# A change to a kernel

A Trainium2 kernel in Tile for eight cores. Each change is traced through the code before it is run; then its result is given, and at the end why.

## The inputs

From the reference program:

~~~python
D_MODEL = 1024
BATCH = 1
SEQ = 256
DEPTH = 2
CHUNK = 64
HEAD_DIM = 64
A_HEADS = 8
A_WIDTH = A_HEADS * HEAD_DIM
A_LEFT_CHUNKS = 8
A_BAND = (A_LEFT_CHUNKS + 1) * CHUNK
REL_CLIP = 256
POOL_WINDOWS = (2, 4, 8, 16)
POOL_GROUPS = 4
POOL_GROUP_DIM = 128
B_WIDTH = POOL_GROUPS * POOL_GROUP_DIM
C_HEADS = 4
C_QK_WIDTH = C_HEADS * 2 * HEAD_DIM
C_V_DIM = 2 * HEAD_DIM
C_WIDTH = C_HEADS * C_V_DIM
Q_BLOCK = 128
ROPE_THETA = 500000.0
ROPE_DIM = HEAD_DIM // 4
N_BRANCH = 3
IN_SIZES = [A_WIDTH] * 3 + [B_WIDTH] + [C_QK_WIDTH] * 2 + [C_WIDTH] + [D_MODEL] * N_BRANCH
D_IN = sum(IN_SIZES)
N_EXPERTS = 64
TOP_K = 8
N_GROUPS = 8
TOPK_GROUPS = 4
EXPERT_DIM = 256
ROUTED_SCALE = 2.5
DISPATCH_BLOCK = 128
DN_ALPHA = (2 * DEPTH) ** 0.25
DN_BETA = (8 * DEPTH) ** -0.25
LN_EPS = 1e-5
RMS_EPS = 1e-5
kernel_name = "hybrid_chunk_causal_moe_trunk"
_drawn_inputs = setup_float32
def setup_float32(seed: int = 0) -> dict:
    key = jax.random.key(0)
    ks = jax.random.split(key, 24)
    L, D, E, F = DEPTH, D_MODEL, N_EXPERTS, EXPERT_DIM
    def nrm(k, shape, scale):
        return jax.random.normal(k, shape, jnp.float32) * scale
    return {
        "x": nrm(ks[0], (BATCH, SEQ, D), 1.0),
        "w_in": nrm(ks[1], (L, D, D_IN), D ** -0.5),
        "rel_bias": nrm(ks[2], (L, A_HEADS, 2 * REL_CLIP + 1), 0.2),
        "pool_w": nrm(ks[3], (L, POOL_GROUPS, POOL_GROUP_DIM, POOL_GROUP_DIM), POOL_GROUP_DIM ** -0.5),
        "pool_scale": 1.0 + nrm(ks[4], (L, B_WIDTH), 0.05),
        "lambda_q1": nrm(ks[5], (L, HEAD_DIM), 0.1),
        "lambda_k1": nrm(ks[6], (L, HEAD_DIM), 0.1),
        "lambda_q2": nrm(ks[7], (L, HEAD_DIM), 0.1),
        "lambda_k2": nrm(ks[8], (L, HEAD_DIM), 0.1),
        "subln_g": 1.0 + nrm(ks[9], (L, C_V_DIM), 0.05),
        "w_branch_a": nrm(ks[10], (L, A_WIDTH, D), A_WIDTH ** -0.5),
        "w_branch_b": nrm(ks[11], (L, B_WIDTH, D), B_WIDTH ** -0.5),
        "w_branch_c": nrm(ks[12], (L, C_WIDTH, D), C_WIDTH ** -0.5),
        "w_out": nrm(ks[13], (L, D, D), D ** -0.5 * DN_BETA),
        "ln1_g": 1.0 + nrm(ks[14], (L, D), 0.05),
        "ln1_b": nrm(ks[15], (L, D), 0.02),
        "router_w": nrm(ks[16], (L, D, E), D ** -0.5),
        "router_bias": nrm(ks[17], (L, E), 0.01),
        "expert_w_gate_up": nrm(ks[18], (L, E, D, 2 * F), D ** -0.5),
        "expert_w_down": nrm(ks[19], (L, E, F, D), F ** -0.5 * DN_BETA),
        "shared_w_gate_up": nrm(ks[20], (L, D, 2 * F), D ** -0.5),
        "shared_w_down": nrm(ks[21], (L, F, D), F ** -0.5 * DN_BETA),
        "ln2_g": 1.0 + nrm(ks[22], (L, D), 0.05),
        "ln2_b": nrm(ks[23], (L, D), 0.02),
    }
def setup_float32(seed=0):
    import zlib
    import numpy as np
    out = dict(_drawn_inputs(seed))
    spreads = {}
    factors = {}
    for name, (base, spread) in spreads.items():
        noise = np.random.default_rng([zlib.crc32(name.encode()), seed]).standard_normal(out[name].shape)
        drawn = base * np.exp(spread * noise) if base else spread * noise
        out[name] = __import__('jax').numpy.asarray(drawn.astype(out[name].dtype))
    for name, factor in factors.items():
        out[name] = (out[name] * factor).astype(out[name].dtype)
    return out
def setup_inputs():
    return {k: jnp.asarray(v).astype(jnp.bfloat16) for k, v in setup_float32(0).items()}
~~~

## The kernel

This version passes the check below. Parts that the changes do not touch are left out, as marked.

~~~python
import numpy as np
import concourse.bass as bass
from concourse import mybir
BF = mybir.dt.bfloat16
F16 = mybir.dt.float16
F32 = mybir.dt.float32
ALU = mybir.AluOpType
ACT = mybir.ActivationFunctionType
AX = mybir.AxisListType
ALL = ("core_a", "core_b", "hbm")
GROUPS = [list(range(8))]
ALPHA = 4 ** 0.25
NEG = -60000.0
def input_shard_spec():
    return {
        "rel_bias": (None, ALL, None),
        "pool_w": (None, ("core_a", "core_b"), None, "hbm"),
        "pool_scale": (None, ALL),
        "w_branch_a": (None, None, ALL),
        "w_branch_b": (None, None, ALL),
        "w_branch_c": (None, None, ALL),
        "expert_w_gate_up": (None, ALL, None, None),
        "expert_w_down": (None, ALL, None, None),
        "shared_w_down": (None, ALL, None),
    }
def _tables():
    p = np.arange(128)
    ident = np.eye(128)
    perm = np.zeros((128, 128))
    cos = np.ones((128, 256))
# ... lines 31 to 52 left out
    iota = np.ones((128, 1)) * (np.arange(64) + 1)[None, :]
    common = np.concatenate([ident, perm, cos, sin, mrow, q2, blk, sel4, tri, np.ones((128, 128)), iota], 1)
    t = np.arange(256)
    per = []
    for r in range(8):
# ... lines 58 to 65 left out
        per.append(np.concatenate([cos[:, q], sin[:, q], mask, m], 1))
    return common.astype(np.float16), np.stack(per).astype(np.float16)
def kernel(tc, ins, outs):
    import contextlib
    with contextlib.ExitStack() as st:
        st.enter_context(tc.manual_schedule())
        _Kernel(tc, ins, outs, st).run()
class _Kernel:
    def __init__(self, tc, ins, outs, st):
        self.tc, self.ins, self.outs, self.nc = tc, ins, outs, tc.nc
        self.pool = st.enter_context(tc.sbuf_pool(name="sb", bufs=1))
        self.wp = st.enter_context(tc.sbuf_pool(name="wp", bufs=1))
        self.ep = st.enter_context(tc.sbuf_pool(name="ep", bufs=8))
        self.wk = st.enter_context(tc.sbuf_pool(name="wk", bufs=1))
        self.psum = st.enter_context(tc.psum_pool(name="ps", bufs=8))
        self.hist = []
        self.gate = None
    def bank(self, name, dt=F32):
        return self.psum.tile([128, 512 if dt == F32 else 1024], dt, tag="b", name=name)
    def after(self, inst, prev, why):
        self.tc.add_manual_dep(inst, prev.name, mybir.DependencyInfo(mybir.DependencyClass.Sync, mybir.DependencyReason.DATA), reason=why)
    def load(self, out, in_, depth=3):
        d = self.nc.sync.dma_start(out=out, in_=in_).ins
        if self.gate is not None:
            self.after(d, self.gate, "exchange first")
            self.gate = None
        if depth and len(self.hist) >= depth:
            self.after(d, self.hist[-depth], "few weight loads in flight")
        self.hist.append(d)
    def load_wz(self, l, depth):
        wz = self.wp.tile([128, 8, 1088], BF, name="wz", tag="wz")
        src = self.ins["w_in"][l].rearrange("(k p) c -> p k c", p=128)
        pid, hd = self.pid, self.hd
        for base, mul, w, o in (
            (2560, hd * 128, 128, 256), (2048, hd * 128, 128, 128),
            (0, pid * 64, 64, 0), (512, pid * 64, 64, 64),
            (3072, hd * 128, 128, 448), (1024, pid * 64, 64, 384), (1536, hd * 128, 128, 576),
            (3584, pid * 128, 128, 704), (4608, pid * 128, 128, 832), (5632, pid * 128, 128, 960),
        ):
            self.load(wz[:, :, o:o + w], src[:, :, bass.ds(mul + base, w)], depth)
        return wz
    def load_mixer_a(self, l, depth):
        wp, ins, load = self.wp, self.ins, self.load
        d = {}
        G = d["G"] = wp.tile([128, 2, 256], BF, name="G", tag="G")
        rb = ins["rel_bias"][l, 0]
        for i in range(2):
            load(G[:, i, :], bass.AP(tensor=rb.tensor, offset=rb.offset + 1 + 128 * i, ap=[[1, 128], [1, 256]]), depth)
        pw = d["pw"] = wp.tile([128, 64], BF, name="pw", tag="pw")
        load(pw[:], ins["pool_w"][l, 0], depth)
        psc = d["psc"] = wp.tile([128, 1], BF, name="psc", tag="psc")
        load(psc[64:128, :], ins["pool_scale"][l].rearrange("(d o) -> d o", o=1), depth)
        sg = d["sg"] = wp.tile([128, 1], BF, name="sg", tag="sg")
        load(sg[:], ins["subln_g"][l].rearrange("(d o) -> d o", o=1), depth)
        return d
    def load_mixer_b(self, l, d, depth):
        wp, ins, load = self.wp, self.ins, self.load
        wab = d["wab"] = wp.tile([128, 8, 128], BF, name="wab", tag="wab")
        wc = d["wc"] = wp.tile([128, 4, 128], BF, name="wc", tag="wc")
        load(wab[0:64], ins["w_branch_a"][l].rearrange("(r p) c -> p r c", p=64), depth)
        load(wab[64:128], ins["w_branch_b"][l].rearrange("(r p) c -> p r c", p=64), depth)
        load(wc[:], ins["w_branch_c"][l].rearrange("(r p) c -> p r c", p=128), depth)
    def load_wo(self, l, d, part, depth):
        if part == 0:
            d["wo"] = self.wp.tile([128, 8, 1024], BF, name="wo", tag="wo")
        s = self.ins["w_out"][l].rearrange("(r p) c -> p r c", p=128)
        self.load(d["wo"][:, 2 * part:2 * part + 2, :], s[:, 2 * part:2 * part + 2, :], depth)
    def load_router(self, l, d, depth):
        wp, ins, load = self.wp, self.ins, self.load
        rw = d["rw"] = wp.tile([128, 8, 64], BF, name="rw", tag="rw")
        load(rw[:], ins["router_w"][l].rearrange("(k p) c -> p k c", p=128), depth)
        rbb = d["rbb"] = wp.tile([32, 64], BF, name="rbb", tag="rbb")
        load(rbb[:], ins["router_bias"][l].partition_broadcast(32), depth)
    def load_shared(self, l, d, depth):
        wp, ins, load = self.wp, self.ins, self.load
        wsg = d["wsg"] = wp.tile([128, 8, 64], BF, name="wsg", tag="wsg")
        ssrc = ins["shared_w_gate_up"][l].rearrange("(k p) c -> p k c", p=128)
        for u in range(2):
            load(wsg[:, :, 32 * u:32 * u + 32], ssrc[:, :, bass.ds(self.pid * 32 + 256 * u, 32)], depth)
        wsd = d["wsd"] = wp.tile([32, 1024], BF, name="wsd", tag="wsd")
        load(wsd[:], ins["shared_w_down"][l], depth)
    def load_expert(self, l, e, depth=3):
        gu = self.ep.tile([128, 8, 512], BF, name="gu", tag="gu")
        s = self.ins["expert_w_gate_up"][l, e].rearrange("(k p) c -> p k c", p=128)
        for h in range(2):
            self.load(gu[:, 4 * h:4 * h + 4, :], s[:, 4 * h:4 * h + 4, :], depth)
        dn = self.ep.tile([128, 2, 1024], BF, name="dn", tag="dn")
        self.load(dn[:], self.ins["expert_w_down"][l, e].rearrange("(k p) c -> p k c", p=128), depth)
        return gu, dn
    def layer_norm(self, t32, l, which, outs):
        nc, wk, V, mm = self.nc, self.wk, self.nc.vector, self.nc.tensor.matmul
        st6 = wk.tile([128, 6], F32, name="st6", tag="st6")
        V.bn_stats(st6[:], t32[:])
        mv = wk.tile([128, 2], F32, name="mv", tag="mv")
# ... lines 160 to 163 left out
        tot = wk.tile([128, 2], F32, name="tot", tag="tot")
        V.tensor_copy(tot[:], pm[:, 0:2])
        nvar = wk.tile([128, 1], F32, name="nvar", tag="nvar")
        V.scalar_tensor_tensor(out=nvar[:], in0=tot[:, 0:1], scalar=tot[:, 0:1], in1=tot[:, 1:2], op0=ALU.mult, op1=ALU.subtract)
        rstd = wk.tile([128, 1], F32, name="rstd", tag="rstd")
        V.tensor_scalar(out=rstd[:], in0=nvar[:], scalar1=-1.0, scalar2=1e-5, op0=ALU.mult, op1=ALU.add)
        nc.gpsimd.tensor_tensor(out=rstd[:], in0=rstd[:], in1=self.mhalf[:], op=ALU.pow)
        u = wk.tile([128, 256], F32, name="u", tag="u")
        V.scalar_tensor_tensor(out=u[:], in0=t32[:], scalar=tot[:, 0:1], in1=self.lnb[:, l, 2 * which, :], op0=ALU.subtract, op1=ALU.mult)
        for o in outs:
            V.scalar_tensor_tensor(out=o[:], in0=u[:], scalar=rstd[:], in1=self.lnb[:, l, 2 * which + 1, :], op0=ALU.mult, op1=ALU.add)
    def collective(self, outs, sems=1):
        return self.tc.collective(replica_groups=GROUPS, shared_outs=outs, sems=sems)
    def run(self):
        nc, tc, ins, pool, wk, bank = self.nc, self.tc, self.ins, self.pool, self.wk, self.bank
        V, S, mm = nc.vector, nc.scalar, nc.tensor.matmul
        pid = self.pid = nc.partition_id()
        half = self.half = pid % 2
        self.hd = pid // 2
        import ml_dtypes
        common, per = _tables()
        common_d = nc.inline_tensor(common, name="common_tab")
        per_d = nc.inline_tensor(per, name="per_tab")
        identb_d = nc.inline_tensor(np.eye(128).astype(ml_dtypes.bfloat16), name="identb_tab")
        n1 = 128 + 128 + 256 + 256 + 192
        xf = ins["x"][0]
        xin = [wk.tile([128, 1024], BF, name=f"xin{i}", tag="ysl", bufs=2) for i in range(2)]
        identb = pool.tile([128, 128], BF, name="identb")
        tab = pool.tile([128, common.shape[1]], F16, name="tab")
        ptab = pool.tile([128, per.shape[2]], F16, name="ptab")
        xres0 = pool.tile([128, 256], BF, name="xres0")
        lamin = pool.tile([128, 4, 2, 64], BF, name="lamin")
        lnp = wk.tile([4, 2, 4, 256], BF, name="lnp", tag="ysb")
        S.dma_start(out=identb[:], in_=identb_d[:, :])
        nc.sync.dma_start(out=xin[0][:], in_=xf[0:128, :])
        S.dma_start(out=xin[1][:], in_=xf[128:256, :])
        S.dma_start(out=tab[:, 0:n1], in_=common_d[:, 0:n1])
        wz = self.load_wz(0, 0)
        nc.sync.dma_start(out=ptab[:], in_=per_d[bass.ds(pid, 1)].rearrange("o p c -> (o p) c"))
        mix = self.load_mixer_a(0, 0)
        for n, k in enumerate(("lambda_q1", "lambda_k1", "lambda_q2", "lambda_k2")):
            nc.sync.dma_start(out=lamin[:, n].rearrange("p l d -> p (l d)"), in_=ins[k].rearrange("l d -> (l d)").partition_broadcast(128))
        nc.sync.dma_start(out=tab[:, n1:], in_=common_d[:, n1:])
        self.load_mixer_b(0, mix, 0)
        for n, k in enumerate(("ln1_g", "ln1_b", "ln2_g", "ln2_b")):
            nc.sync.dma_start(out=lnp[:, :, n, :], in_=ins[k].rearrange("l (j f) -> j l f", j=4))
        for j in range(4):
            nc.sync.dma_start(out=xres0[32 * j:32 * j + 32, :], in_=xf[bass.ds(pid * 32, 32), j * 256:(j + 1) * 256])
        for part in range(4):
            self.load_wo(0, mix, part, 3)
        self.load_router(0, mix, 3)
        self.load_shared(0, mix, 3)
        experts = [self.load_expert(0, e) for e in range(8)]
        o = 0
        cut = {}
        for nm, w in (("ident", 128), ("perm", 128), ("cos", 256), ("sin", 256), ("mrow", 192), ("q2", 128), ("blk", 128), ("sel4", 128), ("tri", 128), ("ones", 128), ("iota", 64)):
            cut[nm] = tab[:, o:o + w]
            o += w
        ident = cut["ident"]
        cosq, sinq, maskc, mg = ptab[:, 0:128], ptab[:, 128:256], ptab[:, 256:512], ptab[:, 512:1024]
        mhalf = self.mhalf = pool.tile([128, 1], F32, name="mhalf")
        V.memset(mhalf[:], -0.5)
        xTc = wk.tile([128, 8, 256], BF, name="xT0", tag="xc")
        for i in range(2):
            pt = bank("pt", BF)
            for c in range(8):
                nc.tensor.transpose(pt[:, c * 128:(c + 1) * 128], xin[i][:, c * 128:(c + 1) * 128], identb[:])
            for a in range(2):
                (V.tensor_copy if a else S.copy)(
                    xTc[:, 4 * a:4 * a + 4, 128 * i:128 * i + 128],
                    pt[:, 512 * a:512 * a + 512].rearrange("p (c t) -> p c t", c=4))
        lnb = self.lnb = pool.tile([128, 2, 4, 256], BF, name="lnb")
        lamv = pool.tile([128, 2], F32, name="lamv")
        ident32 = pool.tile([128, 128], F32, name="ident32")
        blk32 = self.blk32 = pool.tile([128, 128], F32, name="blk32")
        sel4b = pool.tile([4, 128], BF, name="sel4b")
        LAM0 = [0.8 - 0.6 * float(np.exp(-0.3 * l)) for l in range(2)]
        def setup_lambda():
            lp = wk.tile([128, 2, 2, 64], F32, name="lp", tag="th", bufs=2)
            V.tensor_mul(lp[:], lamin[:, 0:4:2], lamin[:, 1:4:2])
            ls = pool.tile([128, 2, 2], F32, name="ls")
            V.tensor_reduce(out=ls[:], in_=lp[:], axis=AX.X, op=ALU.add)
            le = pool.tile([128, 2, 2], F32, name="le")
            S.activation(le[:], ls[:], ACT.Exp)
            V.tensor_sub(lamv[:], le[:, 0, :], le[:, 1, :])
            for l in range(2):
                V.tensor_scalar_add(lamv[:, l:l + 1], lamv[:, l:l + 1], LAM0[l])
        def setup_params():
            V.tensor_copy(ident32[:], ident)
            V.tensor_copy(blk32[:], cut["blk"])
            V.tensor_copy(sel4b[:], cut["sel4"][0:4, :])
            for l in range(2):
                for a in range(2):
                    pb = bank("pb")
                    mm(pb[:], lhsT=sel4b[:], rhs=lnp[:, l, 2 * a:2 * a + 2, :], start=True, stop=True)
                    S.copy(lnb[:, l, 2 * a:2 * a + 2, :].rearrange("p a f -> p (a f)"), pb[:])
        slot_q = lambda c: (c % 2) * 4 + c // 2
        xres = xres0
        xT = None
        for l in range(2):
            if l == 0:
                moving = lambda c: xTc[:, c, :]
                mine_q = lambda c: xTc[:, c, bass.ds(half * 128, 128)]
                r3 = lambda ap: ap
            else:
                moving = lambda c: xT[:, :, slot_q(c), :]
                mine_q = lambda c: xT[:, bass.ds(half * 4, 4), slot_q(c), :]
                r3 = lambda ap: ap.rearrange("p (r t) -> p r t", t=32)
                xTc = wk.tile([128, 8, 256], F16, name="xTc", tag="xc")
                for a in range(2):
                    (V.tensor_copy if a else nc.gpsimd.tensor_copy)(xTc[:].rearrange("p (j a) (r t) -> p a r j t", a=2, r=8)[:, a], xT[:, :, 4 * a:4 * a + 4, :])
            Y = wk.tile([128, 8, 384], F16, name="Y", tag="rx", bufs=2)
            with self.collective([Y[:]]) as cc:
                mt = wk.tile([128, 4096], F16, name="mt", tag="mt")
# ... lines 278 to 281 left out
                msg = wk.tile([128, 384], F16, name="msg", tag="msg")
                bkc, bq, bqk = bank("bkc"), bank("bq"), bank("bqk")
                for k in range(8):
                    mm(r3(bkc[:, 0:256]), lhsT=wz[:, k, 256:384], rhs=moving(k), start=k == 0, stop=k == 7)
                for k in range(8):
                    mm(r3(bq[:, 0:128]), lhsT=wz[:, k, 128:256], rhs=mine_q(k), start=k == 0, stop=k == 7)
                kc = wk.tile([128, 256], F16, name="kc", tag="kc")
                S.copy(kc[:], bkc[:, 0:256])
                qc = wk.tile([128, 128], F16, name="qc", tag="qc")
                S.mul(qc[:], bq[:, 0:128], 0.125)
                for k in range(8):
                    mm(r3(bqk[:, 0:256]), lhsT=wz[:, k, 0:128], rhs=moving(k), start=k == 0, stop=k == 7)
                mm(bkc[:, 256:512], lhsT=cut["perm"], rhs=kc[:], start=True, stop=True)
                mm(bq[:, 128:256], lhsT=cut["perm"], rhs=qc[:], start=True, stop=True)
                kr = wk.tile([128, 256], F16, name="kr", tag="kr")
                k1 = wk.tile([128, 256], F16, name="k1", tag="k1")
                qr = wk.tile([128, 128], F16, name="qr", tag="qr")
                q1 = wk.tile([128, 128], F16, name="q1", tag="q1")
                V.tensor_mul(kr[:], kc[:], cut["cos"])
                V.tensor_mul(qr[:], qc[:], cosq)
                qa = wk.tile([64, 256], F16, name="qa", tag="qa")
                S.mul(qa[:], bqk[0:64, 0:256], 0.125)
                ka = wk.tile([64, 256], F16, name="ka", tag="ka")
                S.copy(ka[:], bqk[64:128, 0:256])
                V.tensor_mul(k1[:], bkc[:, 256:512], cut["sin"])
                V.tensor_add(kr[:], kr[:], k1[:])
                V.tensor_mul(q1[:], bq[:, 128:256], sinq)
                V.tensor_add(qr[:], qr[:], q1[:])
                for i in range(2):
                    bv = bank("bv")
                    for k in range(8):
                        mm(bv[:, 0:320], lhsT=xTc[:, k, 128 * i:128 * i + 128], rhs=wz[:, k, 384:704], start=k == 0, stop=k == 7)
                    S.copy(vt[:, i, :], bv[:, 0:320])
                G = mix["G"]
                sC = [bank(f"sC{c}") for c in range(2)]
                for c in range(2):
                    dst = sC[c][:, 0:256]
                    mm(dst, lhsT=qr[64 * c:64 * c + 64, :], rhs=kr[64 * c:64 * c + 64, :], start=True, stop=False)
                    mm(dst, lhsT=ident, rhs=maskc, start=False, stop=True)
                sA = bank("sA")
                for i in range(2):
# ... lines 323 to 325 left out
                    lo = 256 - n
                    mm(dst, lhsT=ident, rhs=G[:, i, lo:256][:, ::-1], start=False, stop=False)
                    mm(sA[:, 256 * i + n - 64:256 * i + n], lhsT=cut["mrow"][0:1, 0:128], rhs=cut["mrow"][0:1, 128:192], start=False, stop=True)
                pmx = bank("pmx")
# ... lines 330 to 333 left out
                nmx = wk.tile([128, 4], F32, name="nmx", tag="nmx")
                sm = wk.tile([128, 4], F32, name="sm", tag="sm")
                rs = wk.tile([128, 4], F32, name="rs", tag="rs")
# ... lines 337 to 345 left out
                at = wk.tile([128, 256], F16, name="at", tag="at")
# ... lines 347 to 350 left out
                mx = wk.tile([128, 256], F16, name="mx", tag="mx")
                S.copy(mx[:], pmx[:, 0:256])
                def gates(b):
                    bg = bank("bg")
                    for k in range(8):
                        mm(r3(bg[:, 0:256]), lhsT=wz[:, k, 704 + 128 * b:832 + 128 * b], rhs=moving(k), start=k == 0, stop=k == 7)
                    return lambda: S.activation(gt[:, b, :], bg[:, 0:256], ACT.Tanh, scale=0.5)
# ... lines 358 to 374 left out
                jk = wk.tile([128, 128], F16, name="jk", tag="jk")
                ms = wk.tile([128, 1], F32, name="ms", tag="ms")
# ... lines 377 to 379 left out
                sg32 = wk.tile([128, 1], F32, name="sg32", tag="sg32")
                V.tensor_scalar_mul(sg32[:], mix["sg"][:], 1.0 - LAM0[l])
                psc32 = wk.tile([128, 1], F32, name="psc32", tag="psc32")
                V.tensor_copy(psc32[64:128, :], mix["psc"][64:128, :])
                V.tensor_scalar_mul(msg[64:128, 0:256], pyb[64:128, 0:256], psc32[64:128, :])
                on = wk.tile([128, 128], F16, name="on", tag="on")
# ... lines 386 to 397 left out
                xa = wk.tile([128, 256], F32, name="xa", tag="xa")
                V.tensor_scalar_mul(xa[:], xres[:], ALPHA)
                cc.wait_inc(cc.sems[0], inc, acquire=[Y[:]])
            M = wk.tile([128, 8, 32], F16, name="M", tag="M", bufs=1)
            with self.collective([M[:]]) as cc:
# ... lines 403 to 412 left out
                mg_ = wk.tile([128, 256], F16, name="mgd", tag="mgd")
                V.tensor_add(mg_[:], ma[:, 0, :], ma[:, 2, :])
                inc = cc.remote_dma_broadcast_einops(M[:], mg_[:], remote_sem=cc.sems[0], rearrange="R p (S t) -> S p R t")
                rw32 = wk.tile([128, 8, 64], F32, name="rw32", tag="rw32")
                nc.gpsimd.tensor_copy(rw32[:], mix["rw"][:])
                cc.wait_inc(cc.sems[0], inc, acquire=[M[:]])
            x1t = wk.tile([128, 2, 1024], F16, name="x1t", tag="rx", bufs=2)
            wtok = wk.tile([128, 2, 8], F16, name="wtok", tag="wtok")
            with self.collective([x1t[:], wtok[:]], sems=2) as cc:
# ... lines 422 to 425 left out
                t1 = wk.tile([128, 256], F32, name="t1", tag="t")
                V.scalar_tensor_tensor(out=t1[:], in0=bh[:, 0:256], scalar=0.5, in1=xa[:], op0=ALU.mult, op1=ALU.add)
                x1 = wk.tile([128, 256], F32, name="x1", tag="x1")
                self.layer_norm(t1, l, 0, [x1])
                x1h = wk.tile([128, 256], F16, name="x1h", tag="x16")
# ... lines 431 to 435 left out
                x32 = wk.tile([128, 256], F32, name="x32", tag="x32")
# ... lines 437 to 443 left out
                sc = wk.tile([32, 64], F32, name="sc", tag="sc")
# ... lines 445 to 447 left out
                ch = wk.tile([32, 64], F32, name="ch", tag="ch")
                V.tensor_add(ch[:], sc[:], mix["rbb"][:])
                g8 = wk.tile([32, 8, 8], F32, name="g8", tag="g8")
                for g in range(8):
                    V.max(out=g8[:, g, :], in_=ch[:, 8 * g:8 * g + 8])
                gs = wk.tile([32, 8], F32, name="gs", tag="gs")
                V.tensor_add(gs[:], g8[:, :, 0], g8[:, :, 1])
                gm = wk.tile([32, 8], F32, name="gm", tag="gm")
                V.max(out=gm[:], in_=gs[:])
                pen = wk.tile([32, 8], F32, name="pen", tag="pen")
                V.tensor_scalar(out=pen[:], in0=gs[:], scalar1=gm[:, 3:4], scalar2=1.0, op0=ALU.is_ge, op1=ALU.subtract)
                mk = wk.tile([32, 64], F32, name="mk", tag="mk")
                V.scalar_tensor_tensor(out=mk[:].rearrange("p (g e) -> p g e", g=8), in0=pen[:].unsqueeze(2).to_broadcast([32, 8, 8]), scalar=1e30,
                                       in1=ch[:].rearrange("p (g e) -> p g e", g=8), op0=ALU.mult, op1=ALU.add)
                t8 = wk.tile([32, 8], F32, name="t8", tag="t8")
                V.max(out=t8[:], in_=mk[:])
                ws = wk.tile([32, 64], F32, name="ws", tag="ws")
                wsum = wk.tile([32, 1], F32, name="wsum", tag="wsum")
                V.scalar_tensor_tensor(out=ws[:], in0=mk[:], scalar=t8[:, 7:8], in1=sc[:], op0=ALU.is_ge, op1=ALU.mult, accum_out=wsum[:])
                V.reciprocal(wsum[:], wsum[:])
                w16 = wk.tile([32, 64], F16, name="w16", tag="w16")
                V.tensor_scalar(out=w16[:], in0=ws[:], scalar1=wsum[:], scalar2=1.25, op0=ALU.mult, op1=ALU.mult)
                totw = 0
                for i in range(2):
                    totw += cc.remote_dma_broadcast_einops(wtok[:, i, :], w16[i::2, :], remote_sem=cc.sems[1], rearrange="R t (S e) -> S (R t) e")
                cc.wait_inc(cc.sems[0], tot, acquire=[x1t[:]])
                cc.wait_inc(cc.sems[1], totw, acquire=[wtok[:]])
            yr = wk.tile([128, 8, 256], F16, name="yr", tag="rx", bufs=2)
            with self.collective([yr[:]]) as cc:
                xTs = wk.tile([128, 8, 2, 128], F16, name="xTs", tag="xc")
                for i in range(2):
                    pt = bank("pt", F16)
                    for c in range(8):
                        nc.tensor.transpose(pt[:, c * 128:(c + 1) * 128], x1t[:, i, c * 128:(c + 1) * 128], ident)
                    S.copy(xTs[:, :, i, :], pt[:].rearrange("p (c t) -> p c t", c=8))
                mov1 = lambda c: xTs[:, c].rearrange("p i t -> p (i t)")
                msk = wk.tile([128, 2, 8], F16, name="msk", tag="msk")
                V.tensor_single_scalar(out=msk[:], in_=wtok[:], scalar=0.0, op=ALU.is_gt)
                w32 = wk.tile([128, 2, 8], F32, name="w32", tag="w32")
                nc.gpsimd.tensor_copy(w32[:], wtok[:])
                bp = bank("bp")
                mm(bp[:, 0:8], lhsT=cut["tri"], rhs=msk[:, 0, :], start=True, stop=True)
# ... lines 490 to 493 left out
                posm = wk.tile([128, 2, 8], F32, name="posm", tag="posm")
# ... lines 495 to 497 left out
                for c in range(8):
                    mm(bs[0:64, 0:256], lhsT=mix["wsg"][:, c, :], rhs=mov1(c), start=c == 0, stop=c == 7)
                sels, selws, xgs, ups, ysls = {}, {}, {}, {}, {}
                mo = wk.tile([128, 4096], F16, name="mo", tag="mt")
                def sel_stage(p):
                    sel = mo[:, 2048 + 256 * p:2304 + 256 * p].rearrange("p (i s) -> p i s", i=2)
                    for i in range(2):
                        for q in range(2):
                            e = 2 * p + q
                            V.tensor_scalar(out=sel[:, i, 64 * q:64 * q + 64], in0=cut["iota"], scalar1=posm[:, i, e:e + 1], scalar2=None, op0=ALU.is_equal)
                    sels[p] = sel
                def selw_stage(p):
                    sel = mo[:, 3072 + 256 * p:3328 + 256 * p].rearrange("p (i s) -> p i s", i=2)
                    for i in range(2):
                        for q in range(2):
                            e = 2 * p + q
                            nc.gpsimd.tensor_scalar(out=sel[:, i, 64 * q:64 * q + 64], in0=sels[p][:, i, 64 * q:64 * q + 64], scalar1=w32[:, i, e:e + 1], scalar2=None, op0=ALU.mult)
                    selws[p] = sel
                def gather_stage(p):
                    xg = mo[:, 1024 * (p % 2):1024 * (p % 2) + 1024].rearrange("p (c s) -> p c s", c=8)
                    for h in range(2):
                        bx = bank("bx")
                        for c in range(4):
                            for i in range(2):
                                mm(bx[:, 128 * c:128 * c + 128], lhsT=x1t[:, i, (4 * h + c) * 128:(4 * h + c + 1) * 128], rhs=sels[p][:, i, :], start=i == 0, stop=i == 1)
                        (V.tensor_copy if h else S.copy)(xg[:, 4 * h:4 * h + 4, :].rearrange("p c s -> p (c s)"), bx[:])
                    xgs[p] = xg
                def up_stage(p):
                    bh_ = bank("bgu")
                    for q in range(2):
                        gu = experts[2 * p + q][0]
                        for f in range(4):
                            o = 256 * (f // 2) + 128 * q + 64 * (f % 2)
                            for c in range(8):
                                mm(bh_[:, o:o + 64], lhsT=gu[:, c, 128 * f:128 * f + 128], rhs=xgs[p][:, c, 64 * q:64 * q + 64], start=c == 0, stop=c == 7)
                    th = wk.tile([128, 256], F32, name="th", tag="th", bufs=2)
                    S.activation(th[:], bh_[:, 0:256], ACT.Tanh, scale=0.5)
                    V.scalar_tensor_tensor(out=th[:], in0=th[:], scalar=1.0, in1=bh_[:, 0:256], op0=ALU.add, op1=ALU.mult)
                    ht = wk.tile([128, 2, 2, 64], F16, name="ht", tag="ht", bufs=2)
                    V.tensor_mul(ht[:].rearrange("p q f s -> p (q f s)"), th[:], bh_[:, 256:512])
                    ups[p] = ht
                def down_stage(p):
                    ht = ups[p]
                    ysl = wk.tile([128, 1024], F16, name="ysl", tag="ysl", bufs=2)
                    for n in range(2):
                        by = bank("by")
                        for f in range(2):
                            for q in range(2):
                                mm(by[64 * q:64 * q + 64, :], lhsT=ht[:, q, f, :], rhs=experts[2 * p + q][1][:, f, 512 * n:512 * n + 512], start=f == 0, stop=f == 1, tile_position=(0, 64 * q))
                        (S.copy if n else V.tensor_copy)(ysl[:, 512 * n:512 * n + 512], by[:])
                    ysls[p] = ysl
                def scatter_stage(p):
                    for i in range(2):
                        for n in range(2):
                            mm(yb[2 * i + n][:], lhsT=swt[:, p, i, :], rhs=ysls[p][:, 512 * n:512 * n + 512], start=False, stop=p == 3)
                sel_stage(0)
                mxc = wk.tile([128, 1], F32, name="mxc", tag="mxc")
                V.tensor_reduce(out=mxc[:], in_=bp[:, 16:24], axis=AX.X, op=ALU.max)
                mxi = wk.tile([128, 1], mybir.dt.int32, name="mxi", tag="mxi")
                V.tensor_copy(mxi[:], mxc[:])
                ths = wk.tile([32, 256], F32, name="ths", tag="u")
                S.activation(ths[:], bs[0:32, 0:256], ACT.Tanh, scale=0.5)
                us = wk.tile([32, 256], F32, name="us", tag="xa")
                S.mul(us[:], bs[32:64, 0:256], 0.5)
                hs = wk.tile([32, 2, 128], F16, name="hs", tag="hs")
                gather_stage(0)
                sel_stage(1)
                V.scalar_tensor_tensor(out=ths[:], in0=ths[:], scalar=1.0, in1=bs[0:32, 0:256], op0=ALU.add, op1=ALU.mult)
                V.tensor_mul(hs[:].rearrange("p i t -> p (i t)"), ths[:], us[:])
                sel_stage(2)
                sel_stage(3)
                for p in range(4):
                    selw_stage(p)
                for i in range(2):
                    for n in range(2):
                        mm(yb[2 * i + n][:], lhsT=hs[:, i, :], rhs=mix["wsd"][:, 512 * n:512 * n + 512], start=True, stop=False)
                nmax = nc.values_load(mxi[0:1, 0:1], min_val=0, max_val=256)
                with tc.If(nmax > 64):
                    wov = wk.tile([128, 2, 8], F16, name="wov", tag="wov")
                    V.scalar_tensor_tensor(out=wov[:], in0=posm[:], scalar=64.5, in1=w32[:], op0=ALU.is_ge, op1=ALU.mult)
                    for e in range(8):
                        bw = bank("bw")
                        for i in range(2):
                            mm(bw[:, 128 * i:128 * i + 128], lhsT=wov[:, i, e:e + 1].to_broadcast([128, 128]), rhs=ident, start=True, stop=True)
                        wb = wk.tile([128, 256], F16, name="wb", tag="wb")
                        S.copy(wb[:], bw[:, 0:256])
                        for f in range(2):
                            fg = wk.tile([128, 2, 8, 128], BF, name="fg", tag="ysb")
                            fd = wk.tile([128, 1024], BF, name="fd", tag="ysl", bufs=2)
                            for u in range(2):
                                nc.gpsimd.dma_start(out=fg[:, u], in_=ins["expert_w_gate_up"][l, e].rearrange("(k p) c -> p k c", p=128)[:, :, 256 * u + 128 * f:256 * u + 128 * f + 128])
                            nc.gpsimd.dma_start(out=fd[:], in_=ins["expert_w_down"][l, e, 128 * f:128 * f + 128, :])
                            bf = bank("bf")
                            for u in range(2):
                                for c in range(8):
                                    mm(bf[:, 256 * u:256 * u + 256], lhsT=fg[:, u, c, :], rhs=mov1(c), start=c == 0, stop=c == 7)
                            fth = wk.tile([128, 256], F32, name="fth", tag="th", bufs=2)
                            S.activation(fth[:], bf[:, 0:256], ACT.Tanh, scale=0.5)
                            V.scalar_tensor_tensor(out=fth[:], in0=fth[:], scalar=1.0, in1=bf[:, 0:256], op0=ALU.add, op1=ALU.mult)
                            V.tensor_mul(fth[:], fth[:], bf[:, 256:512])
                            fh = wk.tile([128, 256], F16, name="fh", tag="ht", bufs=2)
                            V.tensor_mul(fh[:], fth[:], wb[:])
                            for i in range(2):
                                for n in range(2):
                                    mm(yb[2 * i + n][:], lhsT=fh[:, 128 * i:128 * i + 128], rhs=fd[:, 512 * n:512 * n + 512], start=False, stop=False)
                swt = wk.tile([128, 4, 2, 128], F16, name="swt", tag="swt")
                gather_stage(1)
                up_stage(0)
                bsw = bank("bsw", F16)
                for p in range(4):
                    for i in range(2):
                        nc.tensor.transpose(bsw[:, (2 * p + i) * 128:(2 * p + i + 1) * 128], selws[p][:, i, :], ident)
                S.copy(swt[:].rearrange("p a i t -> p (a i t)"), bsw[:])
                if l == 0:
                    wz = self.load_wz(1, 3)
                    mix_n = self.load_mixer_a(1, 3)
                    self.load_mixer_b(1, mix_n, 3)
                    for part in range(4):
                        self.load_wo(1, mix_n, part, 3)
                    self.load_router(1, mix_n, 3)
                    experts_n = []
                for p in range(4):
                    if p < 3:
                        if p:
                            gather_stage(p + 1)
                        up_stage(p + 1)
                    down_stage(p)
                    if p:
                        scatter_stage(p - 1)
                    if l == 0:
                        experts_n += [self.load_expert(1, 2 * p + q) for q in range(2)]
                scatter_stage(3)
                if l == 0:
                    self.load_shared(1, mix_n, 3)
                ysb = wk.tile([128, 2, 1024], F16, name="ysb", tag="ysb", bufs=1)
                tot = 0
                for i in range(2):
                    for n in range(2):
                        (S.copy if n else V.tensor_copy)(ysb[:, i, 512 * n:512 * n + 512], yb[2 * i + n][:])
                    tot += cc.remote_dma_broadcast_einops(yr[64 * i:64 * i + 64], ysb[:, i, :], remote_sem=cc.sems[0],
                                                          rearrange="R (S t) (j f) -> S (j t) R f", sizes=dict(t=16, j=4))
                V.tensor_scalar_mul(x1[:], x1[:], ALPHA)
                cc.wait_inc(cc.sems[0], tot, acquire=[yr[:]])
            last = l == 1
            rx = wk.tile([128, 8, 256], BF if last else F16, name="xT", tag="rx", bufs=2)
            with self.collective([rx[:]]) as cc:
# ... lines 644 to 646 left out
                t2 = wk.tile([128, 256], F32, name="t2", tag="t")
                V.tensor_add(t2[:], x1[:], bt[:, 0:256])
                if not last:
                    x2 = wk.tile([128, 256], F32, name="x2", tag="x2")
                    x2h = wk.tile([128, 256], F16, name="x2h", tag="x16")
                    self.layer_norm(t2, l, 1, [x2h, x2])
                    pt = bank("ptx", F16)
                    for a in range(2):
                        nc.tensor.transpose(pt[:, a * 128:(a + 1) * 128], x2h[:, a * 128:(a + 1) * 128], ident)
                    xm = wk.tile([128, 256], F16, name="xm", tag="x32")
                    S.copy(xm[:], pt[:, 0:256])
                    inc = cc.remote_dma_broadcast_einops(rx[:], xm[:], remote_sem=cc.sems[0], repeat="R p f -> S p R f")
                    cc.wait_inc(cc.sems[0], inc, acquire=[rx[:]])
                    xT = rx[:].rearrange("p r (c t) -> p r c t", c=8)
                    xres, mix, experts = x2, mix_n, experts_n
                else:
                    xo = wk.tile([128, 256], BF, name="xo", tag="x16")
                    self.layer_norm(t2, l, 1, [xo])
                    inc = cc.remote_dma_broadcast_einops(rx[:], xo[:], remote_sem=cc.sems[0], repeat="R p f -> S p R f")
                    cc.wait_inc(cc.sems[0], inc, acquire=[rx[:]])
                    of = self.outs[0][0].rearrange("(r t) d -> t r d", t=32)
                    for j in range(4):
                        (nc.sync if j % 2 else S).dma_start(out=of[:, :, 256 * j:256 * j + 256], in_=rx[32 * j:32 * j + 32])
~~~

## The check

Each version is built for the chip and then run in the instruction-level simulator with its race detector on. The run must end, and the outputs must be finite and agree with the reference within bounds. A version can fail by a data race, a semaphore race, a deadlock, NaN or inf, wrong values, a read of memory that it has not written, or a refusal by the build. The simulator fills memory that was never written with NaN and refuses most reads of bytes that still belong to an earlier tile. Tile gives a tile its slot at its first write; tiles of one tag take their slots in the order in which the code first writes them, while other ready work may be reordered; a deadlock over slots is found when the kernel is built. The race detector takes semaphore waits and drains, with what follows from them, as order. Queue order serves between TensorE's matmuls and transposes, except in the row-tile case below; on another engine it does not order a compute instruction's write after an earlier compute instruction's read, whatever the distance. It also counts as data races, when nothing orders them, two engines on one PSUM bank and 32-partition quadrant, reads included; two matmuls from different row tiles of one tiling mode into one bank and quadrant; and two Pool instructions in which different Q7 cores both read or both write the same 16 partitions, the cores being counted from each operand's start partition. A wait on an engine's compute instruction covers its earlier compute instructions. Most reads of SBUF or PSUM bytes last written under another tensor's name are refused, padding included.

## Change 1, to the kernel above

~~~diff
--- before.py
+++ after.py
@@ -80,11 +80,12 @@
         self.psum = st.enter_context(tc.psum_pool(name="ps", bufs=8))
         self.hist = []
         self.gate = None
+        self.turn = 0
     def bank(self, name, dt=F32):
         return self.psum.tile([128, 512 if dt == F32 else 1024], dt, tag="b", name=name)
     def after(self, inst, prev, why):
         self.tc.add_manual_dep(inst, prev.name, mybir.DependencyInfo(mybir.DependencyClass.Sync, mybir.DependencyReason.DATA), reason=why)
-    def load(self, out, in_, depth=3):
+    def load(self, out, in_, depth=2):
         d = self.nc.sync.dma_start(out=out, in_=in_).ins
         if self.gate is not None:
             self.after(d, self.gate, "exchange first")
@@ -96,14 +97,13 @@
         wz = self.wp.tile([128, 8, 1088], BF, name="wz", tag="wz")
         src = self.ins["w_in"][l].rearrange("(k p) c -> p k c", p=128)
         pid, hd = self.pid, self.hd
-        for base, mul, w, o in (
-            (2560, hd * 128, 128, 256), (2048, hd * 128, 128, 128),
-            (0, pid * 64, 64, 0), (512, pid * 64, 64, 64),
-            (3072, hd * 128, 128, 448), (1024, pid * 64, 64, 384), (1536, hd * 128, 128, 576),
-            (3584, pid * 128, 128, 704), (4608, pid * 128, 128, 832), (5632, pid * 128, 128, 960),
-        ):
-            self.load(wz[:, :, o:o + w], src[:, :, bass.ds(mul + base, w)], depth)
-        return wz
+        def part(cols):
+            for base, mul, w, o in cols:
+                self.load(wz[:, :, o:o + w], src[:, :, bass.ds(mul + base, w)], depth)
+        part(((2560, hd * 128, 128, 256), (2048, hd * 128, 128, 128),
+              (0, pid * 64, 64, 0), (512, pid * 64, 64, 64),
+              (3072, hd * 128, 128, 448), (1024, pid * 64, 64, 384), (1536, hd * 128, 128, 576)))
+        return wz, lambda: part(((3584, pid * 128, 128, 704), (4608, pid * 128, 128, 832), (5632, pid * 128, 128, 960)))
     def load_mixer_a(self, l, depth):
         wp, ins, load = self.wp, self.ins, self.load
         d = {}
@@ -144,7 +144,7 @@
             load(wsg[:, :, 32 * u:32 * u + 32], ssrc[:, :, bass.ds(self.pid * 32 + 256 * u, 32)], depth)
         wsd = d["wsd"] = wp.tile([32, 1024], BF, name="wsd", tag="wsd")
         load(wsd[:], ins["shared_w_down"][l], depth)
-    def load_expert(self, l, e, depth=3):
+    def load_expert(self, l, e, depth=2):
         gu = self.ep.tile([128, 8, 512], BF, name="gu", tag="gu")
         s = self.ins["expert_w_gate_up"][l, e].rearrange("(k p) c -> p k c", p=128)
         for h in range(2):
@@ -173,7 +173,8 @@
         for o in outs:
             V.scalar_tensor_tensor(out=o[:], in0=u[:], scalar=rstd[:], in1=self.lnb[:, l, 2 * which + 1, :], op0=ALU.mult, op1=ALU.add)
     def collective(self, outs, sems=1):
-        return self.tc.collective(replica_groups=GROUPS, shared_outs=outs, sems=sems)
+        self.turn = 1 - self.turn
+        return self.tc.collective(replica_groups=GROUPS, shared_outs=outs, sems=sems, stream=self.turn)
     def run(self):
         nc, tc, ins, pool, wk, bank = self.nc, self.tc, self.ins, self.pool, self.wk, self.bank
         V, S, mm = nc.vector, nc.scalar, nc.tensor.matmul
@@ -198,11 +199,12 @@
         nc.sync.dma_start(out=xin[0][:], in_=xf[0:128, :])
         S.dma_start(out=xin[1][:], in_=xf[128:256, :])
         S.dma_start(out=tab[:, 0:n1], in_=common_d[:, 0:n1])
-        wz = self.load_wz(0, 0)
-        nc.sync.dma_start(out=ptab[:], in_=per_d[bass.ds(pid, 1)].rearrange("o p c -> (o p) c"))
+        S.dma_start(out=ptab[:], in_=per_d[bass.ds(pid, 1)].rearrange("o p c -> (o p) c"))
+        wz, more = self.load_wz(0, 0)
         mix = self.load_mixer_a(0, 0)
         for n, k in enumerate(("lambda_q1", "lambda_k1", "lambda_q2", "lambda_k2")):
             nc.sync.dma_start(out=lamin[:, n].rearrange("p l d -> p (l d)"), in_=ins[k].rearrange("l d -> (l d)").partition_broadcast(128))
+        more()
         nc.sync.dma_start(out=tab[:, n1:], in_=common_d[:, n1:])
         self.load_mixer_b(0, mix, 0)
         for n, k in enumerate(("ln1_g", "ln1_b", "ln2_g", "ln2_b")):
@@ -210,9 +212,9 @@
         for j in range(4):
             nc.sync.dma_start(out=xres0[32 * j:32 * j + 32, :], in_=xf[bass.ds(pid * 32, 32), j * 256:(j + 1) * 256])
         for part in range(4):
-            self.load_wo(0, mix, part, 3)
-        self.load_router(0, mix, 3)
-        self.load_shared(0, mix, 3)
+            self.load_wo(0, mix, part, 2)
+        self.load_router(0, mix, 2)
+        self.load_shared(0, mix, 2)
         experts = [self.load_expert(0, e) for e in range(8)]
         o = 0
         cut = {}
@@ -571,6 +573,33 @@
                 for i in range(2):
                     for n in range(2):
                         mm(yb[2 * i + n][:], lhsT=hs[:, i, :], rhs=mix["wsd"][:, 512 * n:512 * n + 512], start=True, stop=False)
+                swt = wk.tile([128, 4, 2, 128], F16, name="swt", tag="swt")
+                gather_stage(1)
+                up_stage(0)
+                bsw = bank("bsw", F16)
+                for p in range(4):
+                    for i in range(2):
+                        nc.tensor.transpose(bsw[:, (2 * p + i) * 128:(2 * p + i + 1) * 128], selws[p][:, i, :], ident)
+                S.copy(swt[:].rearrange("p a i t -> p (a i t)"), bsw[:])
+                if l == 0:
+                    wz, more = self.load_wz(1, 2)
+                    more()
+                    mix_n = self.load_mixer_a(1, 2)
+                    self.load_mixer_b(1, mix_n, 2)
+                    for part in range(4):
+                        self.load_wo(1, mix_n, part, 2)
+                    self.load_router(1, mix_n, 2)
+                    experts_n = []
+                for p in range(4):
+                    if p < 3:
+                        if p:
+                            gather_stage(p + 1)
+                        up_stage(p + 1)
+                    down_stage(p)
+                    if p:
+                        scatter_stage(p - 1)
+                    if l == 0:
+                        experts_n += [self.load_expert(1, 2 * p + q) for q in range(2)]
                 nmax = nc.values_load(mxi[0:1, 0:1], min_val=0, max_val=256)
                 with tc.If(nmax > 64):
                     wov = wk.tile([128, 2, 8], F16, name="wov", tag="wov")
@@ -600,35 +629,9 @@
                             for i in range(2):
                                 for n in range(2):
                                     mm(yb[2 * i + n][:], lhsT=fh[:, 128 * i:128 * i + 128], rhs=fd[:, 512 * n:512 * n + 512], start=False, stop=False)
-                swt = wk.tile([128, 4, 2, 128], F16, name="swt", tag="swt")
-                gather_stage(1)
-                up_stage(0)
-                bsw = bank("bsw", F16)
-                for p in range(4):
-                    for i in range(2):
-                        nc.tensor.transpose(bsw[:, (2 * p + i) * 128:(2 * p + i + 1) * 128], selws[p][:, i, :], ident)
-                S.copy(swt[:].rearrange("p a i t -> p (a i t)"), bsw[:])
-                if l == 0:
-                    wz = self.load_wz(1, 3)
-                    mix_n = self.load_mixer_a(1, 3)
-                    self.load_mixer_b(1, mix_n, 3)
-                    for part in range(4):
-                        self.load_wo(1, mix_n, part, 3)
-                    self.load_router(1, mix_n, 3)
-                    experts_n = []
-                for p in range(4):
-                    if p < 3:
-                        if p:
-                            gather_stage(p + 1)
-                        up_stage(p + 1)
-                    down_stage(p)
-                    if p:
-                        scatter_stage(p - 1)
-                    if l == 0:
-                        experts_n += [self.load_expert(1, 2 * p + q) for q in range(2)]
                 scatter_stage(3)
                 if l == 0:
-                    self.load_shared(1, mix_n, 3)
+                    self.load_shared(1, mix_n, 2)
                 ysb = wk.tile([128, 2, 1024], F16, name="ysb", tag="ysb", bufs=1)
                 tot = 0
                 for i in range(2):
@@ -666,4 +669,4 @@
                     cc.wait_inc(cc.sems[0], inc, acquire=[rx[:]])
                     of = self.outs[0][0].rearrange("(r t) d -> t r d", t=32)
                     for j in range(4):
-                        (nc.sync if j % 2 else S).dma_start(out=of[:, :, 256 * j:256 * j + 256], in_=rx[32 * j:32 * j + 32])
+                        (nc.sync, S, nc.gpsimd, nc.sync)[j].dma_start(out=of[:, :, 256 * j:256 * j + 256], in_=rx[32 * j:32 * j + 32])
~~~

### Trace

1. Hunks in order.
 - `self.turn = 0`: a new Python counter.
 - `depth=2` in `load` and `load_expert`: a load waits on `hist[-2]` in place of `hist[-3]`.
 - `load_wz`: seven column pieces at once, the three gate pieces (704:1088) in a returned closure; tag `wz`.
 - `collective`: passes `stream=self.turn`, alternating.
 - Start-up: `ptab` goes to the ACT queue, `more()` comes after the `lamin` loads, depths become 2.
 - MoE: `swt`, `gather_stage(1)`, `up_stage(0)`, `bsw`, the layer 1 loads other than `load_shared` and the p loop move ahead of `values_load` and `tc.If`; `scatter_stage(3)` and `load_shared` stay after. Tags ysl, th, ht, ysb, b.
 - Output: j=2 goes to GpSimd, j=3 to sync.

2. Depth 2. Is a cycle possible? `self.after(d, self.hist[-depth], ...)` always points to a load already appended, so the edges run backwards along one issue order on sync. The first depth-2 load waits on the last but one depth-0 load, which has no such edge itself. Tightening the window adds waits and removes no data dependence, since readers wait on their own loads' semaphores through Tile. No cycle arises from these edges.

3. `load_wz` coverage. The widths are 256:384, 128:256, 0:64, 64:128, 448:576, 384:448 and 576:704, then 704:832, 832:960 and 960:1088. All 1088 columns are written, under one tensor. In layer 0 `more()` runs before the layer loop, hence before `gates(b)` reads `704 + 128 * b`. In layer 1 `more()` follows at once. The closure takes `wz`, `src` and `depth` from its own call, so rebinding `wz` in `run` does not redirect it. Every byte read has a writer.

4. `ptab` on ACT. The destination is [128, 1024] F16 and the source is F16, so no cast is involved; the Trainium skill's DMA page names ACT as an HWDGE issuer just like SP. `pid` is a runtime value already used in sync DMAs, and the related `half` in TensorE operands, so it is not confined to one engine. Readers `cosq`, `maskc` and `mg` come later and Tile gives them the wait.

5. `stream=self.turn`. There are five collectives per layer, ten in all: 1,0,1,0,1 and then 0,1,0,1,0. Could a peer write a receive tile still being read? Each collective names its destinations in `shared_outs`, and each is waited for with `cc.wait_inc(..., acquire=[...])` on `cc.sems` of that context. The local data chain also stays: M is computed from Y, x1t from M, yr from x1t, rx from yr. No two consecutive exchanges are independent. For the tag rx (two slots), yr cannot be offered until Y's slot is released by Y's readers. How a stream maps to queues or semaphores is not printed, and the verdict cannot lean on it; this remains the open risk.

6. Moved block, reads before writes. `swt` is written by `S.copy(swt...)` before `scatter_stage(0)`, which runs at p=1. `selws[p]` for all four p are traced earlier by `selw_stage`. `gather_stage(1)` needs `sels[1]`, traced before. `yb` gets `start=True` from the `hs` matmuls just before the moved block. All names exist.

7. Accumulation in `yb`. New order per bank: shared (start), scatter 0, 1 and 2, then the If's `start=False, stop=False`, then scatter 3 (`stop=p == 3`). The PSUM page of the Trainium skill says that a matmul without first_mm adds where the bit is set; the only `start=True` on these banks is the first one. Other groups use other banks. Addition order changes only in fp32 rounding. `ysb` copies follow scatter 3. The sums keep all their terms.

8. Slots of tag `ysl` (bufs=2) inside the If. At entry p=3 is done: ysls[2] was read by `scatter_stage(2)`, and ysls[3] is written by `down_stage(3)` but read only by `scatter_stage(3)` after the If. So one slot is held across the If and one is free. The If first-writes 16 `fd` tiles (8 e × 2 f). Does the second `fd` need the held slot? Under strict rotation it would, and that would be a build deadlock: the slot's release waits on a scatter behind the If. Under a free pool, fd1 takes ysls[2]'s slot, its last `yb` matmul releases it, fd2 takes the same one, and so on to fd16.

9. Which allocation applies? Tile allocates slots from a free pool. The kernel's PSUM use confirms it: the tag `b` has 8 slots and fills PSUM, so the four `yb` accumulators are among them and stay live through the whole p loop. Meanwhile bx, bgu and by take far more than four further tiles (gathers alone take two each). With strict rotation those would reach a `yb` slot before its release. Thus fd2 reuses fd1's slot, with lost overlap only, and this suspicion closes on `scatter_stage(2)` and the fd1 matmuls, both ahead of fd2.

10. Other tags at the If. `ht`: ups[3] is last read in `down_stage(3)`, before it. `th`: last read in `up_stage(3)`. `ysb` (bufs=1): `fg` in turn, then `ysb` after the If, as before. Banks: `yb` 4 held, with bw and bf taking from the other four; bsw, by and bgu have readers before the If. `posm`, `w32` and `xTs` stay allocated: xTs (tag xc) is followed only by the next layer's `xTc`.

11. Sync queue. The layer 1 expert loads now precede the sync part of `values_load`. The load for p=3 waits for expert slots released by `up_stage(3)` and `down_stage(3)`, which do not depend on the If. `wo`, `wab`, `rw` and `wz` were last read in earlier sections of the layer. `load_shared(1)` still follows all reads of `wsd` and `wsg`. No loop of waits appears.

12. Weights in the If come from DRAM by `ins["expert_w_gate_up"][l, e]`, not from `experts`, so overwriting the expert slots with layer 1 weights earlier does not alter them. `mxi` has its own tag and is intact at the later `values_load`.

13. Output. The four pieces cover columns 0:1024 once each, disjointly. GpSimd takes partitions 64:96; same BF tile, 512-byte runs, no transpose. The Trainium skill allows plain DMAs from GpSimd. `acquire=[rx[:]]` precedes it.

14. Weighing. The riskiest new access is `fd` sharing tag `ysl` with the live ysls[3]; it is closed by free-slot allocation, demonstrated by the `yb` banks. Second is the alternating stream, with no printed line showing harm. The forecast is that the version passes.

Verdict before the run: it passes the check (chance of passing: 77 in 100).

### Result

The version deadlocked.

~~~text
concourse.bass_interp.DeadlockException: Deadlock detected!
Tile fd_1229 (needed by I-1220, BassTileConditionalBlock from kernel.py::604) is waiting for a slot of tag 'ysl' of pool 'wk' (bufs=2); only 1 of that tag's slots is held (by ysl_1179), but this control-flow block can't start until as many are free as its body uses.
If the tiles on a line above must be live at the same time, raise bufs= for their tag or give some of them another tag.
Core 0, ins I-1775, InstMatmult from kernel.py::554 deadlocked waiting for instruction I-1771, InstMatmult from kernel.py::631 to start in instruction I-1775
Core 0, ins I-1775, InstMatmult from kernel.py::554 deadlocked waiting for instruction I-1220, BassTileConditionalBlock from kernel.py::604 to start in instruction I-1775
Core 0, ins I-1776, InstMatmult from kernel.py::554 deadlocked waiting for instruction I-1775, InstMatmult from kernel.py::554 to start in instruction I-1776
Core 0, ins I-1776, InstMatmult from kernel.py::554 deadlocked waiting for instruction I-1772, InstMatmult from kernel.py::631 to start in instruction I-1776
Core 0, ins I-1777, InstMatmult from kernel.py::554 deadlocked waiting for instruction I-1776, InstMatmult from kernel.py::554 to start in instruction I-1777
Core 0, ins I-1780, InstDMACopy from kernel.py::89 deadlocked waiting for instruction I-1220, BassTileConditionalBlock from kernel.py::604 to start in instruction I-1780
Core 0, ins I-1781, InstDMACopy from kernel.py::89 deadlocked waiting for instruction I-1780, InstDMACo
~~~

## Trying a fix

The message, cut at its end, says that fd_1229 waits for tag 'ysl' (bufs=2), one slot being held by ysl_1179, and that block I-1220 starts only once its body's slots are free. Change 1 moved `down_stage(3)` before `tc.If` but left `scatter_stage(3)` after it. So ysls[3] stays live across the block. Its readers, I-1775 onwards, also follow the block's `yb` matmuls. The block waits for the slot and the scatter waits for the block. Reuse of one free slot inside the body, steps 8 and 9, does not help at entry. `fd` needs a tag of which no tile holds a slot there. Tag `rw32` has 2048 bytes per partition, exactly `fd`'s size, and its tile serves the router earlier. The tag's other users, `th`, `ht` and `ysb`, have their earlier readers before the block.

~~~diff
--- before.py
+++ after.py
@@ -613,5 +613,5 @@
                         for f in range(2):
                             fg = wk.tile([128, 2, 8, 128], BF, name="fg", tag="ysb")
-                            fd = wk.tile([128, 1024], BF, name="fd", tag="ysl", bufs=2)
+                            fd = wk.tile([128, 1024], BF, name="fd", tag="rw32")
                             for u in range(2):
                                 nc.gpsimd.dma_start(out=fg[:, u], in_=ins["expert_w_gate_up"][l, e].rearrange("(k p) c -> p k c", p=128)[:, :, 256 * u + 128 * f:256 * u + 128 * f + 128])
~~~

The block no longer asks for `ysl`, so ysls[3] may wait across it for `scatter_stage(3)`. The `rw32` slot is likely free after the router, whose matmuls are left out; layer 1 writes it again after the block. One slot makes each `fd` wait for the last one's matmuls, as `fg` does already, and the space total stays. A fault hidden behind the deadlock, in the alternating streams or the bank demand, remains possible but less likely. Chance of passing: 84 in 100.

The patched version passed the check.

The run confirms that the block can start once `fd` leaves `ysl`; the patched version was not run on a chip. The patch cures the fault for the check and gives up the overlap of two `fd` tiles. The tags `th`, `ht` and `ysb` are not users of `rw32`, as the fix text has it: they are other tags that the block's body uses. That the router reads `rw32` was a guess at left-out lines, though the tag's last reader must precede the block. The passing run shows no harm from the alternating stream or the bank demand, but tested no hunk alone.

## Why change 1 failed

A conditional block is scheduled as one unit and, where the tiles that hold a tag's slots are not used in the block, as with `ysl` here, must find free, before it starts, as many of that tag's slots as its body uses. The rule comes from the message. In the earlier kernel the `If` preceded every `down_stage` of its layer, so no MoE `ysl` tile was live there.

On a chip. The build stops while the instructions are being ordered, so no program exists and nothing reaches a chip.

The trace in hindsight. Step 8 found the very place: "one slot is held across the If and one is free". It then tested only rotation against a free pool inside the body, and assumed that the block may start with one free slot. Step 9 closed the suspicion with the `yb` banks, which are allocated outside any control-flow block and so say nothing about what a block needs at its entry. That the tag has two slots was on the page, since `bufs=2` stands on the `fd` line. How many of them the body uses does not follow from that alone. With one `ysl` slot held and the block still waiting, the message implies that the body uses both; that they must be free beforehand is stated outright only there.

Step 11's "No loop of waits appears" is not refuted for the sync loads it traced: of the DMA copies in the message, the first waits on the block and the next on the first, and no printed line has the block waiting on either. They are held up by the cycle and are no part of it. Step 14 rests on step 9. The stream risk of step 5 is also in the patched version, which keeps that line, and it passed.

To carry over. When work is moved across a `tc.If`, count for each tag the body uses the tiles written before the block, not used in it and last read after it by a reader that waits for the block: one such tile in a two-slot tag of which the body uses both slots deadlocks the build.
